# Recurrent-gate and first query-tile scheduling: statistics matmul, activation-engine evacuation order, and the GpSimd gate product

A Trainium2 kernel in raw Bass, reviewed for correctness before it was run.

## The reference

~~~python
import math
import jax, jax.numpy as jnp
from jax import lax
import numpy as np
D_MODEL = 1024
BATCH = 1
SEQ = 512
DEPTH = 1
D_RNN = 1024
N_RNN_BLOCKS = 8
RNN_BLOCK = D_RNN // N_RNN_BLOCKS
CONV_WIDTH = 4
LRU_C = 8.0
HEAD_DIM = 64
N_Q_HEADS = 16
N_KV_HEADS = 4
Q_PER_KV = N_Q_HEADS // N_KV_HEADS
D_ATTN = N_Q_HEADS * HEAD_DIM
D_KV = N_KV_HEADS * HEAD_DIM
WINDOW = 128
BLOCK = 128
ROPE_DIM = HEAD_DIM // 4
ROPE_THETA = 500000.0
NORM_EPS = 1e-6
OFF_RNN_X = 0
OFF_RNN_G = OFF_RNN_X + D_RNN
OFF_Q = OFF_RNN_G + D_RNN
OFF_K = OFF_Q + D_ATTN
OFF_V = OFF_K + D_KV
OFF_ATTN_G = OFF_V + D_KV
OFF_MERGE_R = OFF_ATTN_G + D_ATTN
OFF_MERGE_A = OFF_MERGE_R + D_MODEL
D_IN = OFF_MERGE_A + D_MODEL
def rms_norm(x, g):
    xf = x.astype(jnp.float32)
    y = xf * lax.rsqrt(jnp.mean(xf * xf, axis=-1, keepdims=True) + NORM_EPS)
    return (y * g.astype(jnp.float32)).astype(x.dtype)
def causal_depthwise_conv(u, w, b):
    C = u.shape[-1]
    y = lax.conv_general_dilated(
        u, w.astype(u.dtype)[:, None, :], window_strides=(1,),
        padding=[(CONV_WIDTH - 1, 0)], dimension_numbers=("NWC", "WIO", "NWC"),
        feature_group_count=C)
    return y + b.astype(u.dtype)
def block_diag_linear(u, w, b):
    B, S, _ = u.shape
    ub = u.reshape(B, S, N_RNN_BLOCKS, RNN_BLOCK)
    y = jnp.einsum("bsnc,ncd->bsnd", ub, w.astype(u.dtype))
    return y.reshape(B, S, D_RNN) + b.astype(u.dtype)
def rg_lru(u, w_a, b_a, w_x, b_x, lam):
    r = jax.nn.sigmoid(block_diag_linear(u, w_a, b_a).astype(jnp.float32))
    i = jax.nn.sigmoid(block_diag_linear(u, w_x, b_x).astype(jnp.float32))
    log_a = -LRU_C * r * jax.nn.softplus(-lam.astype(jnp.float32))
    a = jnp.exp(log_a)
    b = jnp.sqrt(-jnp.expm1(2.0 * log_a)) * (i * u.astype(jnp.float32))
    def combine(c1, c2):
        a1, b1 = c1
        a2, b2 = c2
        return a1 * a2, a2 * b1 + b2
    _, h = lax.associative_scan(combine, (a, b), axis=1)
    return h.astype(u.dtype)
def rope_tables(seq_len):
    pos = jnp.arange(seq_len, dtype=jnp.float32)
    inv_freq = ROPE_THETA ** (-jnp.arange(0, ROPE_DIM, 2, dtype=jnp.float32) / ROPE_DIM)
    ang = pos[:, None] * inv_freq[None, :]
    return jnp.cos(ang)[:, None, :], jnp.sin(ang)[:, None, :]
def apply_partial_rope(t, cos, sin):
    half = ROPE_DIM // 2
    c = cos.astype(t.dtype)
    s = sin.astype(t.dtype)
    t1 = t[..., :half]
    t2 = t[..., half:ROPE_DIM]
    rot = jnp.concatenate([t1 * c - t2 * s, t2 * c + t1 * s], axis=-1)
    return jnp.concatenate([rot, t[..., ROPE_DIM:]], axis=-1)
def sliding_window_attention_with_sinks(q, k, v, sinks):
    B, S, _, _ = q.shape
    nb = S // BLOCK
    qb = q.reshape(B, nb, BLOCK, N_KV_HEADS, Q_PER_KV, HEAD_DIM)
    kb = k.reshape(B, nb, BLOCK, N_KV_HEADS, HEAD_DIM)
    vb = v.reshape(B, nb, BLOCK, N_KV_HEADS, HEAD_DIM)
    zeros = jnp.zeros_like(kb[:, :1])
    kw = jnp.concatenate([jnp.concatenate([zeros, kb[:, :-1]], axis=1), kb], axis=2)
    vw = jnp.concatenate([jnp.concatenate([zeros, vb[:, :-1]], axis=1), vb], axis=2)
    scale = 1.0 / math.sqrt(HEAD_DIM)
    scores = jnp.einsum("bnqkgd,bnjkd->bnkgqj", qb, kw).astype(jnp.float32) * scale
    blk = jnp.arange(nb)[:, None, None]
    q_abs = blk * BLOCK + jnp.arange(BLOCK)[None, :, None]
    k_abs = (blk - 1) * BLOCK + jnp.arange(2 * BLOCK)[None, None, :]
    valid = (k_abs <= q_abs) & (q_abs - k_abs < WINDOW) & (k_abs >= 0)
    scores = jnp.where(valid[None, :, None, None, :, :], scores, -jnp.inf)
    sink = sinks.astype(jnp.float32).reshape(N_KV_HEADS, Q_PER_KV)[None, None, :, :, None]
    m = jnp.maximum(jnp.max(scores, axis=-1), sink)
    p = jnp.exp(scores - m[..., None])
    denom = jnp.sum(p, axis=-1) + jnp.exp(sink - m)
    probs = (p / denom[..., None]).astype(v.dtype)
    out = jnp.einsum("bnkgqj,bnjkd->bnqkgd", probs, vw)
    return out.reshape(B, S, D_ATTN)
def first_inputs(seed: int = 0) -> dict:
    key = jax.random.key(seed)
    ks = jax.random.split(key, 17)
    f32 = jnp.float32
    x = jax.random.normal(ks[0], (BATCH, SEQ, D_MODEL), f32)
    norm_g = 1.0 + 0.02 * jax.random.normal(ks[1], (DEPTH, D_MODEL), f32)
    w_in = jax.random.normal(ks[2], (DEPTH, D_MODEL, D_IN), f32) * D_MODEL ** -0.5
    conv_w = jax.random.normal(ks[3], (DEPTH, CONV_WIDTH, D_RNN), f32) * CONV_WIDTH ** -0.5
    conv_b = 0.02 * jax.random.normal(ks[4], (DEPTH, D_RNN), f32)
    lru_w_a = jax.random.normal(ks[5], (DEPTH, N_RNN_BLOCKS, RNN_BLOCK, RNN_BLOCK), f32) * RNN_BLOCK ** -0.5
    lru_b_a = 0.02 * jax.random.normal(ks[6], (DEPTH, D_RNN), f32)
    lru_w_x = jax.random.normal(ks[7], (DEPTH, N_RNN_BLOCKS, RNN_BLOCK, RNN_BLOCK), f32) * RNN_BLOCK ** -0.5
    lru_b_x = 0.02 * jax.random.normal(ks[8], (DEPTH, D_RNN), f32)
    a0 = jax.random.uniform(ks[9], (DEPTH, D_RNN), f32, 0.9, 0.999)
    lru_lambda = jnp.log(a0) - jnp.log1p(-a0)
    attn_sinks = 0.5 * jax.random.normal(ks[10], (DEPTH, N_Q_HEADS), f32)
    w_rnn_out = jax.random.normal(ks[11], (DEPTH, D_RNN, D_MODEL), f32) * D_RNN ** -0.5
    w_attn_out = jax.random.normal(ks[12], (DEPTH, D_ATTN, D_MODEL), f32) * D_ATTN ** -0.5
    w_o = jax.random.normal(ks[13], (DEPTH, D_MODEL, D_MODEL), f32) * D_MODEL ** -0.5
    final_norm_g = 1.0 + 0.02 * jax.random.normal(ks[14], (D_MODEL,), f32)
    return {"x": x, "norm_g": norm_g, "w_in": w_in, "conv_w": conv_w, "conv_b": conv_b,
            "lru_w_a": lru_w_a, "lru_b_a": lru_b_a, "lru_w_x": lru_w_x, "lru_b_x": lru_b_x,
            "lru_lambda": lru_lambda, "attn_sinks": attn_sinks, "w_rnn_out": w_rnn_out,
            "w_attn_out": w_attn_out, "w_o": w_o, "final_norm_g": final_norm_g}
def first_block(x, norm_g, w_in, conv_w, conv_b, lru_w_a, lru_b_a, lru_w_x, lru_b_x,
              lru_lambda, attn_sinks, w_rnn_out, w_attn_out, w_o, final_norm_g):
    B, S, _ = x.shape
    cos, sin = rope_tables(S)
    for l in range(DEPTH):
        h = rms_norm(x, norm_g[l])
        proj = jnp.einsum("bsd,de->bse", h, w_in[l])
        u = proj[..., OFF_RNN_X:OFF_RNN_G]
        g_rnn = proj[..., OFF_RNN_G:OFF_Q]
        q = proj[..., OFF_Q:OFF_K].reshape(B, S, N_Q_HEADS, HEAD_DIM)
        k = proj[..., OFF_K:OFF_V].reshape(B, S, N_KV_HEADS, HEAD_DIM)
        v = proj[..., OFF_V:OFF_ATTN_G].reshape(B, S, N_KV_HEADS, HEAD_DIM)
        g_attn = proj[..., OFF_ATTN_G:OFF_MERGE_R]
        m_rnn = proj[..., OFF_MERGE_R:OFF_MERGE_A]
        m_attn = proj[..., OFF_MERGE_A:D_IN]
        u = causal_depthwise_conv(u, conv_w[l], conv_b[l])
        y_rnn = rg_lru(u, lru_w_a[l], lru_b_a[l], lru_w_x[l], lru_b_x[l], lru_lambda[l]) * jax.nn.silu(g_rnn)
        q = apply_partial_rope(q, cos, sin)
        k = apply_partial_rope(k, cos, sin)
        y_attn = sliding_window_attention_with_sinks(q, k, v, attn_sinks[l]) * jax.nn.silu(g_attn)
        merged = (jax.nn.sigmoid(m_rnn) * jnp.einsum("bsr,rd->bsd", y_rnn, w_rnn_out[l])
                  + jax.nn.sigmoid(m_attn) * jnp.einsum("bsa,ad->bsd", y_attn, w_attn_out[l]))
        x = x + jnp.einsum("bsd,de->bse", merged, w_o[l])
    return rms_norm(x, final_norm_g)
DEPTH_2 = 2
N_MIXERS = 2
N_HEADS = 16
GROUP = N_HEADS // N_KV_HEADS
IDX_HEADS = 8
IDX_DIM = 64
TOPK_MAX = 256
Q_BLOCK = 128
ROPE_THETA_2 = 10000.0
CONV_WIDTH_2 = 3
FFN_HIDDEN = int(math.ceil(8 * D_MODEL / 3 / 256) * 256)
N_A = (DEPTH_2 + 1) // 2
N_B = DEPTH_2 // 2
Q_COLS = N_HEADS * HEAD_DIM
K_COLS = N_KV_HEADS * HEAD_DIM
V_COLS = N_KV_HEADS * HEAD_DIM
QI_COLS = IDX_HEADS * IDX_DIM
KI_COLS = IDX_DIM
WI_COLS = IDX_HEADS
ATTN_IN_COLS = Q_COLS + K_COLS + V_COLS + QI_COLS + KI_COLS + WI_COLS
def _rmsnorm(x, g):
    xf = x.astype(jnp.float32)
    y = xf * lax.rsqrt(jnp.mean(xf * xf, axis=-1, keepdims=True) + NORM_EPS)
    return (y * g.astype(jnp.float32)).astype(x.dtype)
def _layernorm(x, g, b):
    xf = x.astype(jnp.float32)
    mu = jnp.mean(xf, axis=-1, keepdims=True)
    var = jnp.mean(jnp.square(xf - mu), axis=-1, keepdims=True)
    y = (xf - mu) * lax.rsqrt(var + NORM_EPS)
    return (y * g.astype(jnp.float32) + b.astype(jnp.float32)).astype(x.dtype)
def _rope(x, pos):
    d = x.shape[-1]
    half = d // 2
    inv_freq = ROPE_THETA_2 ** (-(jnp.arange(half, dtype=jnp.float32) * 2.0 / d))
    ang = pos.astype(jnp.float32)[..., None] * inv_freq
    cos = jnp.cos(ang)[:, :, None, :]
    sin = jnp.sin(ang)[:, :, None, :]
    xf = x.astype(jnp.float32)
    x1, x2 = xf[..., :half], xf[..., half:]
    out = jnp.concatenate([x1 * cos - x2 * sin, x2 * cos + x1 * sin], axis=-1)
    return out.astype(x.dtype)
def _dsa_mixer(h, positions, w_in, q_norm_g, k_norm_g, idx_k_ln_g, idx_k_ln_b, w_out):
    Bn, T, _ = h.shape
    proj = h @ w_in
    o0 = 0
    q = proj[..., o0:o0 + Q_COLS].reshape(Bn, T, N_HEADS, HEAD_DIM); o0 += Q_COLS
    k = proj[..., o0:o0 + K_COLS].reshape(Bn, T, N_KV_HEADS, HEAD_DIM); o0 += K_COLS
    v = proj[..., o0:o0 + V_COLS].reshape(Bn, T, N_KV_HEADS, HEAD_DIM); o0 += V_COLS
    qi = proj[..., o0:o0 + QI_COLS].reshape(Bn, T, IDX_HEADS, IDX_DIM); o0 += QI_COLS
    ki = proj[..., o0:o0 + KI_COLS]; o0 += KI_COLS
    wi = proj[..., o0:o0 + WI_COLS]
    q = _rope(_rmsnorm(q, q_norm_g), positions)
    k = _rope(_rmsnorm(k, k_norm_g), positions)
    qi = _rope(qi, positions)
    ki = _rope(_layernorm(ki, idx_k_ln_g, idx_k_ln_b)[:, :, None, :], positions)[:, :, 0, :]
    wi = wi * (IDX_HEADS ** -0.5 * IDX_DIM ** -0.5)
    topk = min(TOPK_MAX, T // 4)
    n_blk = T // Q_BLOCK
    key_idx = jnp.arange(T)
    scale = HEAD_DIM ** -0.5
    def to_blocks(a):
        return jnp.moveaxis(a.reshape(Bn, n_blk, Q_BLOCK, *a.shape[2:]), 1, 0)
    def block_fn(args):
        qb, qib, wib, start = args
        t_idx = start + jnp.arange(Q_BLOCK)
        s = jnp.einsum('bqhd,bsd->bqhs', qib, ki)
        score = jnp.einsum('bqhs,bqh->bqs', jax.nn.relu(s), wib).astype(jnp.float32)
        causal = key_idx[None, :] <= t_idx[:, None]
        score = jnp.where(causal[None], score, -jnp.inf)
        _, sel = lax.top_k(score, topk)
        sel_ok = sel <= t_idx[None, :, None]
        kg = jax.vmap(lambda a, i: a[i])(k, sel)
        vg = jax.vmap(lambda a, i: a[i])(v, sel)
        qg = qb.reshape(Bn, Q_BLOCK, N_KV_HEADS, GROUP, HEAD_DIM)
        logits = jnp.einsum('bqgrd,bqkgd->bqgrk', qg, kg).astype(jnp.float32) * scale
        logits = jnp.where(sel_ok[:, :, None, None, :], logits, -1e30)
        p = jax.nn.softmax(logits, axis=-1).astype(vg.dtype)
        o = jnp.einsum('bqgrk,bqkgd->bqgrd', p, vg)
        return o.reshape(Bn, Q_BLOCK, N_HEADS * HEAD_DIM)
    starts = jnp.arange(n_blk) * Q_BLOCK
    o = lax.map(block_fn, (to_blocks(q), to_blocks(qi), to_blocks(wi), starts))
    o = jnp.moveaxis(o, 0, 1).reshape(Bn, T, N_HEADS * HEAD_DIM)
    return o @ w_out
def _short_conv_mixer(h, w_in, conv_w, w_out):
    proj = h @ w_in
    b_gate, c_gate, u = jnp.split(proj, 3, axis=-1)
    z = c_gate * u
    z = lax.conv_general_dilated(
        z, conv_w[:, None, :].astype(z.dtype),
        window_strides=(1,), padding=[(CONV_WIDTH_2 - 1, 0)],
        dimension_numbers=('NWC', 'WIO', 'NWC'),
        feature_group_count=z.shape[-1])
    return (b_gate * z) @ w_out
def _swiglu(h, w_gate, w_up, w_down):
    return (jax.nn.silu(h @ w_gate) * (h @ w_up)) @ w_down
def second_inputs(seed: int = 0) -> dict:
    key = jax.random.key(seed)
    ks = jax.random.split(key, 20)
    D = D_MODEL
    def nrm(k, shape, s):
        return jax.random.normal(k, shape, dtype=jnp.float32) * s
    x = nrm(ks[0], (BATCH, SEQ, D), 1.0)
    c = nrm(ks[1], (BATCH, D), 1.0)
    positions = (jnp.arange(SEQ, dtype=jnp.int32)[None, :]
                 + jax.random.randint(ks[2], (BATCH, 1), 0, 1024, dtype=jnp.int32))
    ada_w = nrm(ks[3], (DEPTH_2, D, 6 * D), 0.5 * D ** -0.5)
    ada_b = nrm(ks[4], (DEPTH_2, 6 * D), 0.02)
    norm1_g = 1.0 + nrm(ks[5], (DEPTH_2, D), 0.02)
    norm2_g = 1.0 + nrm(ks[6], (DEPTH_2, D), 0.02)
    attn_w_in = nrm(ks[7], (N_A, D, ATTN_IN_COLS), D ** -0.5)
    attn_q_norm_g = 1.0 + nrm(ks[8], (N_A, HEAD_DIM), 0.02)
    attn_k_norm_g = 1.0 + nrm(ks[9], (N_A, HEAD_DIM), 0.02)
    idx_k_ln_g = 1.0 + nrm(ks[10], (N_A, IDX_DIM), 0.02)
    idx_k_ln_b = nrm(ks[11], (N_A, IDX_DIM), 0.02)
    attn_w_out = nrm(ks[12], (N_A, N_HEADS * HEAD_DIM, D), (N_HEADS * HEAD_DIM) ** -0.5)
    conv_w_in = nrm(ks[13], (N_B, D, 3 * D), D ** -0.5)
    conv_w = nrm(ks[14], (N_B, CONV_WIDTH_2, D), CONV_WIDTH_2 ** -0.5)
    conv_w_out = nrm(ks[15], (N_B, D, D), D ** -0.5)
    ffn_w_gate = nrm(ks[16], (DEPTH_2, D, FFN_HIDDEN), D ** -0.5)
    ffn_w_up = nrm(ks[17], (DEPTH_2, D, FFN_HIDDEN), D ** -0.5)
    ffn_w_down = nrm(ks[18], (DEPTH_2, FFN_HIDDEN, D), FFN_HIDDEN ** -0.5)
    return {"x": x, "c": c, "positions": positions,
            "ada_w": ada_w, "ada_b": ada_b, "norm1_g": norm1_g, "norm2_g": norm2_g,
            "attn_w_in": attn_w_in, "attn_q_norm_g": attn_q_norm_g,
            "attn_k_norm_g": attn_k_norm_g, "idx_k_ln_g": idx_k_ln_g,
            "idx_k_ln_b": idx_k_ln_b, "attn_w_out": attn_w_out,
            "conv_w_in": conv_w_in, "conv_w": conv_w, "conv_w_out": conv_w_out,
            "ffn_w_gate": ffn_w_gate, "ffn_w_up": ffn_w_up, "ffn_w_down": ffn_w_down}
def second_block(x, c, positions, ada_w, ada_b, norm1_g, norm2_g,
              attn_w_in, attn_q_norm_g, attn_k_norm_g, idx_k_ln_g, idx_k_ln_b, attn_w_out,
              conv_w_in, conv_w, conv_w_out, ffn_w_gate, ffn_w_up, ffn_w_down):
    c_act = jax.nn.silu(c)
    for i in range(DEPTH_2):
        mod = c_act @ ada_w[i] + ada_b[i]
        sh1, sc1, g1, sh2, sc2, g2 = [m[:, None, :] for m in jnp.split(mod, 6, axis=-1)]
        h = _rmsnorm(x, norm1_g[i]) * (1.0 + sc1) + sh1
        if i % N_MIXERS == 0:
            j = i // N_MIXERS
            y = _dsa_mixer(h, positions, attn_w_in[j], attn_q_norm_g[j], attn_k_norm_g[j],
                           idx_k_ln_g[j], idx_k_ln_b[j], attn_w_out[j])
        else:
            j = i // N_MIXERS
            y = _short_conv_mixer(h, conv_w_in[j], conv_w[j], conv_w_out[j])
        x = x + g1 * y
        h = _rmsnorm(x, norm2_g[i]) * (1.0 + sc2) + sh2
        x = x + g2 * _swiglu(h, ffn_w_gate[i], ffn_w_up[i], ffn_w_down[i])
    return x
def setup_inputs(seed=0):
    out = dict(first_inputs(seed))
    for name, value in second_inputs(seed + 1).items():
        if name != "x":
            out[name + "_2"] = value
    return out
def reference(
    x, norm_g, w_in, conv_w, conv_b, lru_w_a, lru_b_a, lru_w_x, lru_b_x, lru_lambda, attn_sinks,
    w_rnn_out, w_attn_out, w_o, final_norm_g, c_2, positions_2, ada_w_2, ada_b_2, norm1_g_2,
    norm2_g_2, attn_w_in_2, attn_q_norm_g_2, attn_k_norm_g_2, idx_k_ln_g_2, idx_k_ln_b_2,
    attn_w_out_2, conv_w_in_2, conv_w_2, conv_w_out_2, ffn_w_gate_2, ffn_w_up_2, ffn_w_down_2,
):
    x = first_block(
        x, norm_g, w_in, conv_w, conv_b, lru_w_a, lru_b_a, lru_w_x, lru_b_x, lru_lambda,
        attn_sinks, w_rnn_out, w_attn_out, w_o, final_norm_g,
    )
    return second_block(
        x, c_2, positions_2, ada_w_2, ada_b_2, norm1_g_2, norm2_g_2, attn_w_in_2,
        attn_q_norm_g_2, attn_k_norm_g_2, idx_k_ln_g_2, idx_k_ln_b_2, attn_w_out_2, conv_w_in_2,
        conv_w_2, conv_w_out_2, ffn_w_gate_2, ffn_w_up_2, ffn_w_down_2,
    )
_drawn_inputs = setup_inputs
def setup_inputs(seed=0):
    import zlib
    import numpy as np
    out = dict(_drawn_inputs(seed))
    spreads = {}
    factors = {'norm_g': 7.012,
     'conv_b': 3.225,
     'lru_b_a': 8.0,
     'lru_b_x': 8.0,
     'attn_sinks': 8.0,
     'norm1_g_2': 4.044,
     'norm2_g_2': 6.439,
     'attn_q_norm_g_2': 8.0,
     'attn_k_norm_g_2': 8.0,
     'idx_k_ln_g_2': 8.0,
     'idx_k_ln_b_2': 8.0}
    for name, (base, spread) in spreads.items():
        noise = np.random.default_rng([zlib.crc32(name.encode()), seed]).standard_normal(out[name].shape)
        drawn = base * np.exp(spread * noise) if base else spread * noise
        out[name] = __import__('jax').numpy.asarray(drawn.astype(out[name].dtype))
    for name, factor in factors.items():
        out[name] = (out[name] * factor).astype(out[name].dtype)
    return out
~~~

## The kernel before

This version passed the check below.

Parts that the change does not touch are left out, as marked.

~~~python
from contextlib import ExitStack, contextmanager
import math
import numpy as np
import concourse.bass as bass
from concourse import mybir
F32 = mybir.dt.float32
F32R = mybir.dt.float32r
I32 = mybir.dt.int32
ACT = mybir.ActivationFunctionType
ALU = mybir.AluOpType
AXX = mybir.AxisListType.X
P = 128
S = 512
KC = 8
NB = S // P
BIG = KC * S
HD = 64
NKV = 4
TILE = KC * P
HALF = TILE // 2
FFN_CHUNKS = 22
FFN_GROUPS = [8, 8, 6]
EPS = 1e-6
SCALE = HD ** -0.5
NEG = -1e30
TAKEN = -3e38
NRL = 5
TOPK = 128
CST = {}
# ... lines 30 to 34 left out
CST_COLS = _at
PRM = {}
# ... lines 37 to 42 left out
PRM_COLS = _at
# ... lines 44 to 105 left out
FILL = [[("gr", 0), ("gr", 1)], [("gr", 2), ("gr", 3)], [("ga", 2), ("ga", 3)], [("gr", 4), ("gr", 5)],
        [("gr", 6), ("gr", 7)], [("ga", 4), ("ga", 5)], [("ga", 6), ("ga", 7)]] + \
       [[("mr", j), ("R", j)] for j in range(8)]
T_U, T_Q, T_K, T_V, T_GA, T_FILL = 0, 8, 16, 18, 20, 22
T_MA = T_FILL + 2 * len(FILL)
T_WO = T_MA + 16
# ... lines 112 to 114 left out
T_CONV = T_FFN0 + 2 * FFN_CHUNKS + 24
T_CONVB = T_CONV + 16
T_CO = T_CONVB + 8
T_FFN1 = T_CO + 8
T_END = T_FFN1 + 2 * FFN_CHUNKS + 24
ADA_W = KC * P
ADA_COLS = 6 * KC
ADA_AT = {t: a for a, t in enumerate(range(T_FILL, T_WO + 2))}
ADA_MA = ADA_AT[T_MA]
# ... lines 124 to 156 left out
def build(nc, x, stream, ada, crow, lru_w, prm, cst, rope1, pos, out):
    with ExitStack() as ctx:
# ... lines 159 to 167 left out
        X = at("X", BIG, unit[0])
        H_hi = at("H_hi", BIG, unit[1], F32R)
        H_lo = at("H_lo", BIG, unit[2], F32R)
        U = at("U", BIG, unit[3])
        MG = at("MG", BIG, unit[3])
        MG_hi = at("MG_hi", BIG, unit[3], F32R)
        R = at("R", BIG, unit[4])
        YR_hi = at("YR_hi", BIG, unit[4], F32R)
        MG_lo = at("MG_lo", BIG, unit[4], F32R)
        Q = at("Q", BIG, unit[5])
        YA_hi = at("YA_hi", BIG, unit[5], F32R)
        I = at("I", BIG, unit[6])
        YR_lo = at("YR_lo", BIG, unit[6], F32R)
        LW = at("LW", 2 * KC * P, unit[7])
        T = at("T", BIG, unit[7])
        GA = at("GA", BIG, unit[7])
        YA_lo = at("YA_lo", BIG, unit[7], F32R)
        QI = at("QI", 4 * S, unit[3])
        BIAS = at("BIAS", 4 * S, unit[3] + BIG * 2)
        SB2 = at("SB2", 2 * 4 * S, unit[4])
        PT2 = at("PT2", 4 * S, unit[6])
        RL = at("RL", NRL * S, unit[6] + S * 8)
        WORK = at("WORK", S, unit[6] + S * 28)
        SCALL = at("SCALL", 3 * S, unit[7])
# ... lines 192 to 194 left out
        ZC = at("ZC", BIG, unit[3])
        B_hi = at("B_hi", BIG, unit[4], F32R)
        B_lo = at("B_lo", BIG, unit[5], F32R)
        RAW = at("RAW", 4 * TILE)
        W_hi = at("W_hi", 4 * HALF, dt=F32R)
        W_lo = at("W_lo", 4 * HALF, dt=F32R)
        KD = at("KD", NKV * S)
        V = at("V", NB * 2 * P)
        AW = at("AW", 4 * ADA_W)
        CROW = at("CROW", ADA_W)
        CS = at("CS", CST_COLS)
        PR = at("PR", PRM_COLS)
        MOD = at("MOD", 2 * 48)
        MODR = at("MODR", 2 * 48)
        MODQ = at("MODQ", 4)
        COL = at("COL", 96)
        SM = at("SM", 64)
        roped = cursor[0]
        ROPE = at("ROPE", 2 * S)
# ... lines 214 to 216 left out
        KI = at("KI", S, sb1)
        WIS = at("WIS", S, sb1 + S * 4)
        WI = at("WI", NB * 8, sb1 + S * 8)
        XC = at("XC", S, sb1 + S * 12)
        SQ = at("SQ", 2 * S, unit[7] + S * 24)
        QR = at("QR", 3 * S, unit[4])
        QN = at("QN", 3 * S, unit[4] + S * 12)
        RAB = at("RAB", 2 * S, unit[6])
        SS = at("SS", S, unit[7] + S * 20)
        ssg = cursor[0]
        SSG = at("SSG", S)
        YT2 = at("YT2", 4 * P, ssg)
        VC = at("VC", 2 * 24)
        VK = at("VK", 3 * 24)
        VQ = at("VQ", 3 * 64 + 32)
        HALF_NEG = at("HALF_NEG", 1)
# ... lines 233 to 238 left out
        SPR = at("SPR", 4 * P, sb1)
        YT = at("YT", 2 * P)
        LQ = G1
        assert cursor[0] <= nc.sbuf_usable_end, (cursor[0], nc.sbuf_usable_end)
        ps = [ctx.enter_context(nc.psum_tensor(f"bank{b}", [P, S], F32)) for b in range(8)]
        def sem(name):
            return ctx.enter_context(nc.semaphore(name))
# ... lines 246 to 263 left out
        rows_out, u_raw = sem("rows_out"), sem("u_raw")
        u_done, gate_mm, gate_out = sem("u_done"), sem("gate_mm"), sem("gate_out")
        b2_done, root_b = sem("b2_done"), sem("root_b")
        ta_done, iu_done, states_done = sem("ta_done"), sem("iu_done"), sem("states_done")
        qraw, rot_mm, rope_done, v_done = sem("qraw"), sem("rot_mm"), sem("rope_done"), sem("v_done")
        x1_zero, half_in = sem("x1_zero"), [sem(f"half_in{k}") for k in range(3)]
# ... lines 270 to 296 left out
        SPN = COL[:, 0:8]
# ... lines 298 to 306 left out
        STEPS = att_steps(1) + att_steps(2)
        PT_COUNT = [0]
# ... lines 309 to 314 left out
        def _(sp):
# ... lines 316 to 350 left out
            for t in range(0, T_FFN0):
                if t == T_QKV2 + 13:
                    keys_across(0)
                    keys_across(1)
                if T_Q < t <= T_Q + 10:
                    swap_halves(t - T_Q - 1)
                raw(Tile(t + 4))
                if t == 1:
                    sp.dma_start(LW[:], lru_w).then_inc(lru_in, 16)
                if t == 4:
                    sp.dma_start(CROW[:], crow).then_inc(crow_in, 16)
                    sp.dma_start(ROPE[:], rope1).then_inc(rope_in, 16)
                if T_Q <= t < T_Q + 4:
                    ada_load(t - T_Q, t - T_Q, False)
                if t in ADA_AT:
                    ada_load(ADA_AT[t] % 4, ADA_AT[t] + 4)
# ... lines 367 to 387 left out
        def _(pe):
# ... lines 389 to 447 left out
            def square_sums(z, parts, last, need=None):
                pe.wait_ge(*(need or ((sq_done, 8 * z + 8) if last else (ss_step, 8 * z + 8 - len(parts)))))
                for i, squares in enumerate(parts):
                    for n in range(NB):
                        c = 4 * i + n
# ... lines 453 to 486 left out
            def gates(i):
                j = U_ORDER[i]
                pe.wait_ge(u_done, i + 1)
                if i:
                    pe.wait_ge(gate_out, 2 * i)
                else:
                    pe.wait_ge(lru_in, 16)
                    pe.wait_ge(u_raw, 2)
                pe.matmul(ps[3][:], LW[:, j * P:(j + 1) * P], ch(U, j), start=True, stop=True)
                pe.matmul(ps[4][:], LW[:, (KC + j) * P:(KC + j + 1) * P], ch(U, j),
                          start=True, stop=True).then_inc(gate_mm, 1)
            def qk(s, heads=range(4)):
                g, n, keys = STEPS[s]
# ... lines 500 to 542 left out
                    if c == 3:
                        pe.wait_ge(pt_dve, 2 * (s - 28) + 1)
                    for h in range(4):
                        src = (s % 2) * 4 * width + h * w + c * P
                        to = (h % 2 * 2 + h // 2) * P
                        mm = pe.transpose(ps[banks[c]][:, to:to + P], SB[:, src:src + P], cs("ident"))
                    mm.then_inc(pt_mm, 1)
            def pv(s):
                g, n, keys = STEPS[s]
                PT = PT1 if s < 16 else PT2
                if 0 < s <= 16:
                    pe.wait_ge(yy_done, s)
                elif s > 16:
                    pe.wait_ge(yt_out, s - 16)
                if s >= 16:
                    pe.wait_ge(spread_out, s - 15)
                for c, kb in enumerate(keys):
                    if s < 28:
                        pe.wait_ge(pt_out, PT_OUT(s) + c + 1)
                    else:
                        pe.wait_ge((pt_dve, pt_out)[c // 2], (2 * (s - 28), PT_OUT(s))[c // 2] + c % 2 + 1)
                    at_col = kb * 2 * P + V_ORDER[s // 16][g] * HD
                    for odd in range(2):
                        mm = pe.matmul(ps[6][odd * HD:(odd + 1) * HD, 0:2 * P], V[:, at_col:at_col + HD],
                                       PT[:, c * S + odd * 2 * P:c * S + (odd + 1) * 2 * P],
                                       start=(c == 0), stop=(c == len(keys) - 1))
                mm.then_inc(pv_mm, 1)
            def first_sums():
                pe.wait_ge(consts_in, 16)
                pe.wait_ge(ss_step, 7)
                for n in range(NB):
                    mm = pe.matmul(ps[4][:, n:n + 1], SS[:, n * P:(n + 1) * P], cs("sel_all"), start=True, stop=True)
                mm.then_inc(stat_mm, 1)
            def raw_chunk(tile, dst, k):
                if k % 4 == 0:
                    pe.wait_ge(lo_done, tile.n * 2 + k // 4 + 1)
                c = ((2 * tile.slot + k // 4) % 4) * HALF + (k % 4) * P
                wh, wl = W_hi[:, c:c + P], W_lo[:, c:c + P]
                pe.wait_ge(raw_hi_done, k + 1)
                pe.matmul(dst[:], wh, ch(YA_hi, k), start=(k == 0), stop=False)
                pe.matmul(dst[:], wl, ch(YA_hi, k), start=False, stop=False)
                pe.wait_ge(raw_lo_done, k + 1)
                mm = pe.matmul(dst[:], wh, ch(YR_lo, k), start=False, stop=(k == KC - 1))
                if tile.n == 0 and k % 4 == 3:
                    mm.then_inc(used, 1)
                if tile.n == 1 and k == 7:
                    mm.then_inc(used, 2)
            pe.sem_inc(bank_free[0], 2)
            pe.sem_inc(bank_free[1], 1)
            busy(20, None)
            for ks in ((0, 1), (2,), (3,), (4,), (5,), (6,)):
                for k in ks:
                    raw_chunk(Tile(0), ps[5], k)
                for k in ks:
                    raw_chunk(Tile(1), ps[6], k)
            raw_chunk(Tile(0), ps[5], 7)
            first_sums()
            raw_chunk(Tile(1), ps[6], 7)
            busy(3, None)
            pe.wait_ge(rinv_done, 1)
            stat_rows(16, 2).then_inc(stat_mm, 1)
            busy(5, None)
            linear_pair(2, 0)
            for t, (mid, end) in ((4, (None, 0)), (5, (None, 1)), (6, (2, 3)), (7, (4, 5)), (T_Q, (6, 7))):
                linear(Tile(t), H_hi, H_lo, between=lambda k: gates(mid) if k == 3 and mid is not None else None)
                gates(end)
            for c in range(1, 10):
                linear(Tile(T_Q + c), H_hi, H_lo)
            values(Tile(T_V))
            for _ in range(8):
                pe.matmul(ps[7][:], H_hi[:, 0:P], ch(H_hi, 0), start=True, stop=True)
            pe.wait_ge(rope_done, 10)
            qk(0)
            linear(Tile(T_GA), H_hi, H_lo)
            linear(Tile(T_GA + 1), H_hi, H_lo)
            qk(1)
            def filler(t, kind, j):
                if kind == "R":
                    linear(Tile(t), YR_hi, YR_lo, first=(lambda k: (a_lo_done, k + 1)) if j == 0 else None)
                else:
                    linear(Tile(t), H_hi, H_lo)
            def last_step(k):
                if k == 2:
                    turn_probs(15)
                if k == 5:
                    pv(15)
            for s in range(16):
                pair = FILL[s] if s < len(FILL) else []
                if pair:
                    filler(T_FILL + 2 * s, *pair[0])
                if s == 15:
                    linear(Tile(T_MA), H_hi, H_lo, between=last_step)
                    break
                turn_probs(s)
                if s < 14:
                    qk(s + 2)
                if pair:
                    filler(T_FILL + 2 * s + 1, *pair[1])
                if s == 0:
                    pe.wait_ge(v_done, 2)
                pv(s)
            def ma_body(i):
                for q in range(1 if isinstance(i, int) else 0, 4):
                    tile = Tile(T_MA + q, i)
                    if q % 2 == 0:
                        linear(tile, H_hi, H_lo)
                    else:
                        linear(tile, YA_hi, YA_lo,
                               first=(lambda k: (y_lo_done, 16)) if q == 1 and isinstance(i, int) else None)
            ma_body(0)
            with pe.Fori(1, 4) as i:
                ma_body(i)
# ... lines 655 to 772 left out
            linear_pair(T_QKV2, 1)
            for c, body in enumerate((in_qi1, in_qi2, in_qi3, in_k0, in_k1)):
                linear(Tile(T_QKV2 + 2 + c), H_hi, H_lo, between=body, own=c > 0)
            index(1, 7)
# ... lines 777 to 848 left out
        def _(act):
# ... lines 850 to 901 left out
            for k in range(KC):
                if k == 2:
                    split_hi(Tile(3), (1,))
                if k == 5:
                    split_hi(Tile(4), (0,))
                act.wait_ge(t1_done, k + 1)
                act.copy(ch(H_hi, k), ch(G1, k % 2)).then_inc(h_hi_done, 1)
            act.copy(SS[:, :], ps[2][:]).then_inc(rows_out, 1)
            def gates_out(i):
                j = U_ORDER[i]
                act.wait_ge(gate_mm, i + 1)
                act.activation(ch(R, j), ps[3][:], ACT.Sigmoid, bias=pr("b_a", j)).then_inc(gate_out, 1)
                act.activation(ch(I, j), ps[4][:], ACT.Sigmoid, bias=pr("b_x", j)).then_inc(gate_out, 1)
            def u_out(t):
                tile = Tile(t)
                ready(tile)
                bank = ps[PAIR_BANK if t == 2 else tile.bank]
                act.copy(ch(Q, t), bank[:]).then_inc(u_raw, 1)
                act.activation(ch(U, t), bank[:], ACT.Identity, scale=pr("conv_w", 24 + t),
                               bias=pr("conv_b", t)).then_inc(u_raw, 1)
                if t > 2:
                    act.wait_ge(u_raw, 2 * (t - 1))
                    act.sem_inc(bank_free[tile.bank], 1)
            split_hi(Tile(4), (1,))
            u_out(2)
            u_out(3)
            split_hi(Tile(5))
            for t, todo in ((4, (0,)), (5, (1, 2)), (6, (3, 4)), (7, (5,))):
                u_out(t)
                if t < 7:
                    split_hi(Tile(t + 2))
                for i in todo:
                    gates_out(i)
            def evac1(c):
                tile = Tile(T_Q + c)
                ready(tile)
                if c >= 3:
                    act.wait_ge(rope_done, c - 2)
                act.copy(ch(QR1, c % 3), ps[tile.bank][:]).then_inc(qraw, 1)
                act.wait_ge(qraw, c + 1)
                act.sem_inc(bank_free[tile.bank], 1)
            def roots_b(j0, j1):
                for j in range(j0, j1):
                    act.wait_ge(b2_done, j + 1)
                    act.activation(ch(T, j), ch(T, j), ACT.Sqrt).then_inc(root_b, 1)
            def tanh_exp(j):
                act.wait_ge(prm_done, 4)
                act.activation(ch(T, j), ch(R, j), ACT.Tanh, scale=SPN[:, j:j + 1]).then_inc(ta_done, 1)
                act.wait_ge(ta_done, 3 * j + 1)
                act.activation(ch(R, j), ch(R, j), ACT.Exp, scale=COL[:, 72 + j:73 + j]).then_inc(ta_done, 1)
                if j >= 2:
                    act.wait_ge(b2_done, j - 1)
                act.wait_ge(ta_done, 3 * j + 2)
                act.activation(ch(LQ, j % 2), ch(R, j), ACT.Square).then_inc(ta_done, 1)
            for c in range(10):
                if c < 9:
                    split_hi(Tile(T_Q + c + 1))
                if c == 9:
                    split_hi(Tile(T_V + 1), (0,))
                if c == 0:
                    gates_out(6)
                    gates_out(7)
                    act.wait_ge(gate_out, 16)
                if c < 8:
                    tanh_exp(c)
                evac1(c)
                if c == 8:
                    split_hi(Tile(T_V))
            def values_out(tile, v):
                ready(tile.next())
                for b in range(2):
                    act.copy(V[:, b * S:(b + 1) * S], ps[b][:]).then_inc(v_done, 1)
                for b in range(2):
                    act.wait_ge(v_done, v + b + 1)
                    act.sem_inc(bank_free[b], 1)
            split_hi(Tile(T_V + 1), (1,))
            roots_b(0, 8)
            split_hi(Tile(T_GA), (0,))
            values_out(Tile(T_V), 0)
            split_hi(Tile(T_GA), (1,))
            def exps(s):
                g, n, keys = STEPS[s]
                w = len(keys) * P
                SB, width = (SB1, 2 * P) if s < 16 else (SB2, S)
                m = (s % 2) * 24
                act.wait_ge(negm_done, s + 1)
                for h in range(4):
                    a = (s % 2) * 4 * width + h * w
                    if s < 16:
                        act.activation(SB[:, a:a + w], SB[:, a:a + w], ACT.Exp, bias=SM[:, m + 4 + h:m + 5 + h],
                                       accum_out=SM[:, m + 8 + h:m + 9 + h]).then_inc(exp_done, 1)
                    else:
                        act.activation(SB[:, a:a + w], SB[:, a:a + w], ACT.Exp, bias=SM[:, m + 4 + h:m + 5 + h],
                                       scale=q_scale(n, 4 * g + h),
                                       accum_out=SM[:, m + 8 + h:m + 9 + h]).then_inc(exp_done, 1)
                if s < 16:
                    act.activation(SM[:, m + 12:m + 16], SM[:, m + 12:m + 16], ACT.Exp).then_inc(exp_done, 1)
            def probs_out(s, chunks=None):
                g, n, keys = STEPS[s]
                PT = PT1 if s < 16 else PT2
                banks = PT_BANKS[s // 16]
                if s:
                    act.wait_ge(pv_mm, s)
                for c in range(0 if s < 28 else 2, len(keys)) if chunks is None else chunks:
                    act.wait_ge(pt_mm, PT_COUNT[s] + c + 1)
                    act.copy(ch(PT, c), ps[banks[c]][:]).then_inc(pt_out, 1)
            def y_region(t, s):
                g, n, _ = STEPS[s]
                return t[:, :].rearrange("p (k t) -> p k t", t=S)[:, 2 * g:2 * g + 2, n * P:(n + 1) * P]
            def spread_copy(s):
                act.wait_ge(spread_mm, s - 15)
                if s > 17:
                    act.wait_ge(yt_out, s - 17)
                act.copy(SPR[:, (s % 2) * 2 * P:(s % 2 + 1) * 2 * P], ps[6][:, 2 * P:4 * P]).then_inc(spread_out, 1)
            def heads_hi(s):
                if s < 16:
                    act.wait_ge(yy_done, s + 1)
                    heads = YT[:, :]
                else:
                    act.wait_ge(yt_out, s - 15)
                    heads = YT2[:, (s % 2) * 2 * P:(s % 2 + 1) * 2 * P]
# ... lines 1023 to 1233 left out
                                split_hi(Tile(t0 + q + 1, i))
                    elif layer == 0:
                        residual_squares(t0, c0)
                    else:
                        for q in range(7):
                            split_hi(Tile(t0 + q + 1))
            ffn(T_FFN0, 0, 24, 32)
            root(4, 1)
            norm_hi(3, lambda k: mod(1, 0, k), Tile(T_CONV + 2))
            pair_body(T_CONV, 0, ACT.Copy, 24 + 22, None, 24 + 22, True)
            with act.Fori(1, 4) as i:
                pair_body(T_CONV, i, ACT.Copy, 24 + 22, None, 24 + 22)
            with act.Fori(0, 2) as i:
                for q in range(4):
                    split_hi(Tile(T_CONVB + q + 1, i))
                    product_hi(ch(B_hi, i * 4 + q), i * 4 + (24 + 22 + 8 + q), q % 2)
            residual_squares(T_CO, 40)
            root(5, 1)
            norm_hi(4, lambda k: mod(1, 3, k), Tile(T_FFN1 + 2))
            ffn2_p = 24 + 22 + 8 + 8
            pn = ffn2_p
            fnn = 24 + 22 + 8
            for kind, t0, bodies, _ in ffn_parts(T_FFN1, 1):
                if kind[0] == "gu":
                    if kind[1] == 0:
                        pair_body(t0, 0, ACT.Silu, pn, A_hi[0], fnn, True)
                    with act.Fori(1 if kind[1] == 0 else 0, bodies) as i:
                        pair_body(t0, i, ACT.Silu, pn, A_hi[kind[1] % 2], fnn)
                    pn += 2 * bodies
                    fnn += 2 * bodies
                elif kind[1] < 2:
                    with act.Fori(0, bodies) as i:
                        for q in range(4):
                            split_hi(Tile(t0 + q + 1, i))
                else:
                    for q in range(7):
                        split_hi(Tile(t0 + q + 1))
        @block.gpsimd
        def _(pool):
            pool.memset(MG_hi[:, 0:S].bitcast(F32), 1.0).then_inc(ones_done, 1)
            pool.memset(HALF_NEG[:, 0:1], -0.5).then_inc(pool_chain, 1)
            for x in QX1[:2]:
                pool.memset(x[:, :], 0.0).then_inc(pool_chain, 1)
            pool.memset(QX1[2][:, :], 0.0).then_inc(x1_zero, 1)
            pool.wait_ge(pool_chain, 3)
            def low_half(tile, half):
                sl = (2 * tile.slot + half) % 4
                pool.wait_ge(hi_done, tile.n * 2 + (half + 1))
                c = tile.slot * TILE + half * HALF
                w = slice(sl * HALF, (sl + 1) * HALF)
                pool.tensor_tensor(W_lo[:, w], RAW[:, c:c + HALF], W_hi[:, w], ALU.subtract).then_inc(lo_done, 1)
            pool.wait_ge(lo_done, 6)
            for t in range(3, T_Q + 1):
                for half in range(2):
                    low_half(Tile(t), half)
            for j in range(KC):
                pool.wait_ge(gate_out, 2 * KC)
                pool.wait_ge(u_done, j + 1)
                pool.tensor_tensor(ch(I, j), ch(I, j), ch(U, j), ALU.mult).then_inc(iu_done, 1)
            def power(i):
                pool.wait_ge(head_var, i + 1)
                if i < 3:
                    v, r = VK[:, 24 * i:24 * i + 8], VK[:, 24 * i + 8:24 * i + 16]
                else:
                    c, n = Q_PARTS[i - 3]
                    v, r = VQ[:, 64 + c:64 + c + n], VQ[:, c:c + n]
                pool.tensor_tensor(r, v, HALF_NEG[:, 0:1].to_broadcast([P, r.shape[1]]), ALU.pow).then_inc(head_pow, 1)
            def index_sum(h):
                u, w = 12 + h, S
                dst = SCALL[:, 2 * S:3 * S]
                pool.wait_ge(relu_done, u + 1)
                rl, wcol = RL[:, (u % NRL) * S:(u % NRL) * S + w], WI[:, 24 + h:25 + h]
                if h == 0:
                    pool.tensor_scalar(dst, rl, wcol, None, ALU.mult).then_inc(relu_used, 1)
                else:
                    pool.tensor_scalar(rl, rl, wcol, None, ALU.mult).then_inc(sum_step, 1)
                    pool.wait_ge(sum_step, h)
                    pool.wait_ge(relu_used, u)
                    pool.tensor_tensor(dst, dst, rl, ALU.add).then_inc(relu_used, 1)
                if h == 7:
                    pool.wait_ge(relu_used, u + 1)
                    pool.tensor_tensor(dst[:, w - P:w], dst[:, w - P:w], cs("mask_diag"), ALU.add).then_inc(sum_step, 1)
            def times_cosine(i):
                pool.wait_ge(head_in, i + 1)
                pool.wait_ge(rope_done, 10 + i - 1)
                pool.tensor_tensor(ch(QR, i % 2), ch(QN, (i + 1) % 3), ROPE[:, 0:S], ALU.mult).then_inc(q_cos, 1)
            power(0)
            power(1)
            power(2)
            pool.wait_ge(kd_done, 2)
            for i in range(6, 14):
                if i in (11, 13):
                    power(3 if i == 11 else 4)
                if i >= 10:
                    times_cosine(i)
                if i < 10:
                    index_sum(2 * (i - 6))
                    times_cosine(i)
                    index_sum(2 * (i - 6) + 1)
            power(5)
            def y_region(t, s):
                g, n, _ = STEPS[s]
                return t[:, :].rearrange("p (k t) -> p k t", t=S)[:, 2 * g:2 * g + 2, n * P:(n + 1) * P]
            for s in range(16, 31):
                pool.wait_ge(y_hi_done, s + 1)
                heads = YT2[:, (s % 2) * 2 * P:(s % 2 + 1) * 2 * P].rearrange("p (k t) -> p k t", k=2)
                pool.tensor_tensor(y_region(YA2_lo, s), heads, y_region(YA_hi, s), ALU.subtract).then_inc(y_lo_done, 1)
        @block.vector
        def _(dve):
            chain = Tally(dve_chain)
            def link(ins):
                chain.up(ins)
                dve.wait_ge(dve_chain, chain.n)
# ... lines 1347 to 1419 left out
            def decay_columns():
# ... lines 1421 to 1428 left out
                for odd in (15, 13, 11, 9, 7, 5, 3, 1):
                    link(dve.scalar_tensor_tensor(out=acc, in0=acc, scalar=1.0 / odd, in1=s2 if odd > 1 else s_,
                                                  op0=ALU.add, op1=ALU.mult))
                link(dve.tensor_scalar(COL[:, 72:80], COL[:, 72:80], 0.0, 8.0, ALU.max, ALU.mult))
                link(dve.scalar_tensor_tensor(out=acc, in0=acc, scalar=16.0, in1=COL[:, 72:80], op0=ALU.mult, op1=ALU.add))
                dve.tensor_scalar(COL[:, 72:80], acc, -1.0, None, ALU.mult).then_inc(prm_done, 2)
            def raw_lo(k):
                dve.wait_ge(raw_hi_done, k + 1)
                dve.scalar_tensor_tensor(out=ch(YR_lo, k), in0=ch(X, k), scalar=pr("norm_g", k), in1=ch(YA_hi, k),
                                         op0=ALU.mult, op1=ALU.subtract).then_inc(raw_lo_done, 1)
            def add_square(k):
                dve.wait_ge(sq_done, k + 1)
                if k > 1:
                    dve.wait_ge(ss_step, k - 1)
                dve.tensor_tensor(SS[:, :], ch(R, 0) if k == 1 else SS[:, :], ch(R, k), ALU.add).then_inc(ss_step, 1)
            split_lo(Tile(0), (0,))
            raw_lo(0)
            split_lo(Tile(0), (1,))
            raw_lo(1)
            add_square(1)
            split_lo(Tile(1), (0,))
            raw_lo(2)
            add_square(2)
            split_lo(Tile(1), (1,))
            for k in range(3, 7):
                raw_lo(k)
                add_square(k)
            add_square(7)
            raw_lo(7)
            split_lo(Tile(2), (0,))
            variance(0, 1)
            inverse(0, 1)
            split_lo(Tile(2), (1,))
            dve.wait_ge(stat_mm, STAT_ROWS(0))
            norm_lo(0, lambda k: pr("norm_g", k))
            for i, t in enumerate(U_ORDER):
                src = ch(Q, t)
                if t < 2:
                    ready(Tile(1))
                    dve.wait_ge(rows_out, 1)
                    link(dve.tensor_tensor(src, ps[5 + t][:], SS[:, :], ALU.mult))
                    link(dve.tensor_scalar(ch(U, t), src, pr("conv_w", 24 + t), pr("conv_b", t), ALU.mult, ALU.add))
                else:
                    dve.wait_ge(u_raw, 2 * (t - 1))
                for d in (1, 2, 3):
                    dst = U[:, t * S + d:(t + 1) * S]
                    ins = dve.scalar_tensor_tensor(out=dst, in0=src[:, 0:S - d], scalar=pr("conv_w", 8 * (3 - d) + t),
                                                   in1=dst, op0=ALU.mult, op1=ALU.add)
                    if d < 3:
                        link(ins)
                ins.then_inc(u_done, 1)
                if i == 4:
                    decay_columns()
            dve.wait_ge(lo_done, 2 * T_Q + 2)
            def lru_b(j):
                dve.wait_ge(ta_done, 3 * j + 3)
                link(dve.scalar_tensor_tensor(out=ch(T, j), in0=ch(LQ, j % 2), scalar=1.0, in1=ch(T, j),
                                              op0=ALU.add, op1=ALU.mult))
                dve.sem_inc(b2_done, 1)
            def lru_scan(j):
                dve.wait_ge(root_b, j + 1)
                dve.wait_ge(iu_done, j + 1)
                link(dve.tensor_tensor(ch(T, j), ch(T, j), ch(I, j), ALU.mult))
                dve.tensor_tensor_scan(ch(U, j), ch(R, j), ch(T, j), 0.0, ALU.mult, ALU.add).then_inc(states_done, 1)
            def rope1_out(c):
                if c == 0:
                    dve.wait_ge(rope_in, 16)
                dve.wait_ge(half_in[c % 3], 64 * (c // 3 + 1))
                a, b = ch(QR1, c % 3), QX1[c % 3][:, :]
                dve.tensor_tensor(a, a, ROPE[:, 0:S], ALU.mult)
                link(dve.tensor_tensor(b, b, ROPE[:, S:2 * S], ALU.mult))
                if c < 8:
                    link(dve.tensor_tensor(ch(Q, c), a, b, ALU.add))
                else:
                    add_keys(c - 8, a, b)
                dve.sem_inc(rope_done, 1)
            def add_keys(kc, a, b):
                for half in range(2):
                    rows = slice(64 * half, 64 * half + 64)
                    for other in range(2):
                        to = slice(64 * other, 64 * other + 64)
                        link(dve.tensor_tensor(KD[to, KD_AT(2 * kc + half, other):KD_AT(2 * kc + half, other) + S],
                                               a[rows, :], b[rows, :], ALU.add))
            for c in range(9):
                t = T_Q + c
                split_lo(Tile(t + 1))
                if c > 1:
                    rope1_out(c - 2)
                if c:
                    lru_b(c - 1)
                ada_at(t)
            split_lo(Tile(T_V))
            split_lo(Tile(T_V + 1), (0,))
            rope1_out(7)
            rope1_out(8)
            split_lo(Tile(T_V + 1), (1,))
            lru_scan(0)
            lru_scan(1)
            rope1_out(9)
            split_lo(Tile(T_GA), (0,))
            lru_scan(2)
            split_lo(Tile(T_GA), (1,))
            lru_scan(3)
            lru_scan(4)
            def scores(s):
                g, n, keys = STEPS[s]
                w = len(keys) * P
                m = (s % 2) * 24
                if s >= 2:
                    dve.wait_ge(pt_mm, PT_COUNT[s - 1])
                dve.wait_ge(qk_mm, 4 * s + 4)
                for h in range(4):
                    src = ps[2 + h % 2][:, (h // 2) * 256:(h // 2) * 256 + w]
                    mask = CS[:, CST["mask_diag"][0] - (w - P):CST["mask_diag"][0] + P]
                    a = (s % 2) * 4 * 2 * P + h * w
                    dve.tensor_tensor_reduce(out=SB1[:, a:a + w], in0=src, in1=mask, scale=SCALE,
                                             scalar=pr("sinks", 4 * g + h), op0=ALU.add, op1=ALU.max,
                                             accum_out=SM[:, m + h:m + h + 1]).then_inc(ttr_done, 1)
                dve.wait_ge(ttr_done, 4 * s + 4)
# ... lines 1548 to 1595 left out
            GA_NEED = [2, 4, 6, 8]
# ... lines 1597 to 1649 left out
            A, K, SG = SB1[:, S:2 * S], SB1[:, 2 * S:3 * S], SB1[:, 3 * S:4 * S]
# ... lines 1651 to 1661 left out
            def sine_argument():
                link(dve.tensor_scalar(K, A, math.pi / 2, None, ALU.add))
                link(dve.tensor_scalar(A, A, lim, -lim, ALU.min, ALU.max))
                link(dve.tensor_scalar(SG, A, cs("sin_sign"), None, ALU.mult))
            def cosine_argument():
                link(dve.tensor_scalar(A, K, math.pi, -2 * math.pi, ALU.is_gt, ALU.mult))
                link(dve.tensor_tensor(K, K, A, ALU.add))
                link(dve.tensor_scalar(K, K, lim, -lim, ALU.min, ALU.max))
                dve.sem_inc(xc_done, 1)
            def ma_body(i):
# ... lines 1672 to 1694 left out
            for k in range(KC):
# ... lines 1696 to 1708 left out
                if k == 7:
                    split_lo(Tile(T_WO + 9), (1,))
                for g, sums in enumerate((SS, SSG) if k < 7 else ()):
                    c = 8 + 2 * k + g
                    dve.wait_ge(sq_done, c + 1)
# ... lines 1714 to 1803 left out
            def index_sum(u):
# ... lines 1805 to 1807 left out
                dve.wait_ge(relu_done, u + 1)
                for x, h in enumerate(heads):
                    rl = RL[:, (u % NRL) * S + x * w:(u % NRL) * S + (x + 1) * w]
                    wcol = WI[:, n * 8 + h:n * 8 + h + 1]
# ... lines 1812 to 1821 left out
            def select(rounds):
                for r in range(rounds_done[0], rounds_done[0] + rounds):
# ... lines 1824 to 1826 left out
                    if q == 0 and n == 3:
                        dve.wait_ge(sum_step, 8)
                    link(dve.max(M8, score if q == 0 else work))
                    link(dve.match_replace(work, M8, score if q == 0 else work, TAKEN))
                    if q == TOPK // 8 - 1:
# ... lines 1832 to 1901 left out
            def score(s, h):
# ... lines 1903 to 1909 left out
                dve.tensor_tensor_reduce(out=SB2[:, a:a + w], in0=ps[QK_BANK(s, h)][:, 0:w], in1=BIAS[:, n * S:n * S + w],
                                         scale=1.0, scalar=-3e38, op0=ALU.add, op1=ALU.max,
                                         accum_out=SM[:, m + h:m + h + 1]).then_inc(ttr_done, 1)
            def minus_max(s):
# ... lines 1914 to 2088 left out
TWO_PI_PARTS = []
# ... lines 2090 to 2096 left out
QK_BANKS = (2, 7, 5, 3)
PT_BANKS = ((4, 5), (0, 1, 4, 0))
PAIR_BANK = 3
U_ORDER = (1, 0, 2, 3, 4, 5, 6, 7)
Q_PARTS = ((0, 32), (32, 24), (56, 8))
V_ORDER = ((0, 1, 2, 3), (2, 3, 0, 1))
IDX_UNITS = 20
IDX_PAIRS = ((0, 2), (1, 3), (4, 6), (5, 7))
ROUNDS_Q = [4, 5, 4, 4, 4, 3]
ROUNDS_S = [1, 1, 1, 1, 1, 2, 2, 2, 2, 2, 2]
# ... lines 2107 to 2128 left out
def kernel(**inputs):
# ... lines 2130 to 2167 left out
    put("q_g", np.tile(a["attn_q_norm_g_2"][0], 2)[:, None])
    put("k_g", np.tile(a["attn_k_norm_g_2"][0], 2)[:, None])
    put("ki_g", np.tile(a["idx_k_ln_g_2"][0], 2)[:, None])
    put("ki_b", np.tile(a["idx_k_ln_b_2"][0], 2)[:, None])
# ... lines 2172 to 2181 left out
    for name, arr in arrays.items():
        arrays[name] = arr = np.ascontiguousarray(arr)
        args.append(nc.dram_tensor(name, arr.shape, mybir.dt.from_np(arr.dtype), kind="ExternalInput").ap())
    args.append(nc.dram_tensor("y_t", (P, BIG), F32, kind="ExternalOutput").ap())
# ... lines 2186 to 2189 left out
~~~

## The change

The change tightens the schedule around the RG-LRU gates and the first query tiles. The norm's column sums are issued before the last raw chunk of tile 0, so the variance can start sooner. On the activation engine, query tile 0 is evacuated and tile `T_Q + 2` is split before the last gate pair, which frees the matmul bank and the weight slot earlier. GpSimd multiplies each input gate by its `U` chunk as soon as that gate exists, following `U_ORDER`, and the scan's wait is adapted to that order.

~~~diff
--- before.py
+++ after.py
@@ -594,10 +594,10 @@
                 for k in ks:
                     raw_chunk(Tile(0), ps[5], k)
                 for k in ks:
                     raw_chunk(Tile(1), ps[6], k)
+            first_sums()
             raw_chunk(Tile(0), ps[5], 7)
-            first_sums()
             raw_chunk(Tile(1), ps[6], 7)
             busy(3, None)
             pe.wait_ge(rinv_done, 1)
             stat_rows(16, 2).then_inc(stat_mm, 1)
@@ -953,19 +953,22 @@
                     act.wait_ge(b2_done, j - 1)
                 act.wait_ge(ta_done, 3 * j + 2)
                 act.activation(ch(LQ, j % 2), ch(R, j), ACT.Square).then_inc(ta_done, 1)
             for c in range(10):
-                if c < 9:
+                if c < 9 and c != 1:
                     split_hi(Tile(T_Q + c + 1))
                 if c == 9:
                     split_hi(Tile(T_V + 1), (0,))
                 if c == 0:
                     gates_out(6)
+                    evac1(0)
+                    split_hi(Tile(T_Q + 2))
                     gates_out(7)
                     act.wait_ge(gate_out, 16)
                 if c < 8:
                     tanh_exp(c)
-                evac1(c)
+                if c:
+                    evac1(c)
                 if c == 8:
                     split_hi(Tile(T_V))
             def values_out(tile, v):
                 ready(tile.next())
@@ -1285,11 +1288,11 @@
             pool.wait_ge(lo_done, 6)
             for t in range(3, T_Q + 1):
                 for half in range(2):
                     low_half(Tile(t), half)
-            for j in range(KC):
-                pool.wait_ge(gate_out, 2 * KC)
-                pool.wait_ge(u_done, j + 1)
+            for i, j in enumerate(U_ORDER):
+                pool.wait_ge(gate_out, 2 * i + 2)
+                pool.wait_ge(gate_mm, i + 1)
                 pool.tensor_tensor(ch(I, j), ch(I, j), ch(U, j), ALU.mult).then_inc(iu_done, 1)
             def power(i):
                 pool.wait_ge(head_var, i + 1)
                 if i < 3:
@@ -1486,9 +1489,9 @@
                                               op0=ALU.add, op1=ALU.mult))
                 dve.sem_inc(b2_done, 1)
             def lru_scan(j):
                 dve.wait_ge(root_b, j + 1)
-                dve.wait_ge(iu_done, j + 1)
+                dve.wait_ge(iu_done, max(j + 1, 2))
                 link(dve.tensor_tensor(ch(T, j), ch(T, j), ch(I, j), ALU.mult))
                 dve.tensor_tensor_scan(ch(U, j), ch(R, j), ch(T, j), 0.0, ALU.mult, ALU.add).then_inc(states_done, 1)
             def rope1_out(c):
                 if c == 0:
~~~

## The check

The check is the build for the chip, then a run in the instruction-level simulator with its race detector on. The run must end, and the outputs must be finite and agree with the reference within bounds. The ways it can end:

A. it passes
B. a data race: two accesses to the same memory (SBUF, PSUM or DRAM) that nothing orders, a PSUM bank conflict among them
C. a semaphore race: a wait that different increments can meet, or an increment or clear that is not ordered with a wait and can change what the wait sees
D. deadlock or hang: instructions wait on each other for ever, whether the build finds the cycle, the simulator stops, or the run times out
E. NaN or inf turns up in an output or on the way
F. wrong values: finite, but they differ from the reference by more than the check allows
G. a read of memory that was never written or still holds another tile's data, or an access out of bounds
H. the build refuses the kernel: no space, an operand or instruction that the hardware rules do not allow, or a check of the builder such as low-precision accumulation
I. the chip stops the program with an error

## The review, before the run

**`first_sums` moved ahead of chunk 7.**
- It waits for `ss_step` 7. VectorE runs `add_square(7)` before `raw_lo(7)`, and the old `raw_chunk(Tile(0), ps[5], 7)` already waited for `raw_lo_done` 8. That wait therefore already implied the seventh sum, so no new cycle arises through VectorE or ScalarE.
- The sums go to `ps[4]`, while the open accumulation groups are in `ps[5]` and `ps[6]`. `SS` is not overwritten until ScalarE's `rows_out` copy, which comes after the statistics.
- `stat_mm` gets the same increments in the same order.
- One new edge exists: tile 0's second `used` increment now also follows `consts_in`. It would hang only if the constants were loaded behind something that needs that increment. The visible SP loop loads `LW`, `CROW` and `ROPE` but no constants, so that load belongs to an omitted part, most likely the prelude.

**ScalarE order at c = 0.** It is now split 9, `gates_out(6)`, `evac1(0)`, split 10, `gates_out(7)`.
- `evac1(0)` needs `linear(Tile(8))`, in which PE issues `gates(6)` after chunk 3. That needs `u_done` 7 and `gate_out` 12, and `gates_out(5)` has already supplied the latter. `gates(7)` comes after the linear, so the evacuation does not depend on `gates_out(7)`.
- Split 10 reuses tile 8's halves of `W_hi`, which are finished once that linear is complete. `raw(Tile(10))` is issued by SP at t = 6, before any `swap_halves`.
- The splits still run 9, 10, 11, and so on: c = 1 is skipped and c = 2 does `T_Q + 3`. `hi_done` counts keep their meaning. `evac1` runs exactly once per c.
- `gates(7)` waits for `gate_out` 14, which `gates_out(6)` supplies earlier in ScalarE's order. There is no cycle.

**`T` over `LW`.** Both start at `unit[7]`, and `tanh_exp(0)` overwrites weights that the gates read. `act.wait_ge(gate_out, 16)` still stands before it, so all eight gate pairs are finished.

**`QR1[0]` written earlier.**
- Its allocation is not shown. It coexists with `T`, `LQ`, `R`, `I`, `U` and `Q`, so it cannot share their live storage.
- Completion of the linear carries `u_done` 7, hence `norm_lo`, `decay_columns` (i == 4) and all convolutions but the last. That last one touches only chunk 7 of `Q` and `U`.
- The `QX1[0]` memset stays ordered before the half-swap DMA: Pool waits for `pool_chain` 3, then raises `lo_done`, which PE needs before `qraw` can rise.

**GpSimd product.**
- For step i, `gate_out` 2i+2 means both sigmoids of `U_ORDER[i]` are written.
- `gate_mm` i+1 follows PE's wait for `u_done` i+1, so that `U` chunk is complete and PE has read it.
- At j = 0 the old `u_done` j+1 named chunk 1 and not chunk 0; the blanket wait for 16 covered that. The new indices pair correctly on their own.
- Pool's low halves for tiles 3 to 8 still come first. Nothing before the product waits for `iu_done`.

**`lru_scan`.**
- Products now complete in order 1, 0, 2, 3, and so on. Scan 0 needs two completions, and `max(j + 1, 2)` gives 2. Scan 1 gives 2; scan j ≥ 2 gives j+1.
- A plain j+1 would have let scan 0 read an unmultiplied `I[0]`; this is handled.
- The scan overwrites `U[j]` only after Pool and PE have read it.

**PSUM banks.** `gates` reuses `ps[3]` and `ps[4]` only after `gate_out` 2i. Bank 0 is released only after `qraw` confirms the copy. The bank rule in the Trainium skill's "PSUM — Partial Sum Buffer" page is kept by these semaphores.

**Semaphores and numerics.** `gate_out`, `gate_mm`, `iu_done` and `qraw` each have one incrementing engine, in program order. Operands and arithmetic are unchanged, with no new shapes or dtypes.

The least trusted place is the early `evac1(0)`, because `QR1`'s storage is not visible; next is the omitted `consts_in` load.

Chances: A 0.90, B 0.04, C 0.01, D 0.025, E 0.003, F 0.01, G 0.005, H 0.005, I 0.002.

Forecast: A.

## The result

The version passed the check. It also gave the right result on a Trainium2 chip.

## Which parts matter

Each of these was run through the same check:

- the change without its part at lines 598 to 599 (from `raw_chunk(Tile(0), ps[5], 7)`) of the kernel before: passed the check
- the change without its part at lines 1289 to 1291 (from `for j in range(KC):`) of the kernel before: passed the check
- the change without its part at lines 1490 to 1490 (from `dve.wait_ge(iu_done, j + 1)`) of the kernel before: failed with a data race ("RaceCondition: Single-core race (core 0) / READ(I_60) without proper synchronization with prior op WRITE(I_60) which is Pool instruction #24, but this READ is only synchronized with Pool instructions through #23. / Prior Instruction I-11978 :  PL TensorTensor wait:S[gate_mm]>=2 out=[dt.float32@I_60_set:[[4096, 128], [1, 512]]] in=[dt.float32@I_60_set:[[4096, 128], [1, 512]], dt.float32@U_52_set:[[4096, 128], [1, 512]]] op=AluOpType.mult  update:S[iu_done]++1")

## Why

The change moves work earlier in three places. In each, a wait still covers the data that the moved work touches.

**Products against scans.** A run bears directly on this place. GpSimd now follows `U_ORDER = (1, 0, 2, 3, 4, 5, 6, 7)`, so `iu_done` 1 means that chunk 1 is multiplied, and `iu_done` 2 means that chunks 1 and 0 are. `lru_scan(0)` reads `ch(I, 0)` and therefore needs 2. `max(j + 1, 2)` gives 2, 2, 3, 4 and so on.

With that line left at `dve.wait_ge(iu_done, j + 1)`, the check stopped with a data race. The prior write carries `wait:S[gate_mm]>=2`. Since the new wait is `gate_mm` i + 1, that is i = 1, the product of chunk `U_ORDER[1]` = 0. The read was "only synchronized with Pool instructions through #23", which is one product short.

With the old GpSimd loop kept and the new scan wait in place, the version passed. In ascending order, a wait of `max(j + 1, 2)` is never less than j + 1. So the new wait suits both orders, while the new order does not suit the old wait.

**Inputs of the product.**
- ScalarE raises `gate_out` twice per gate pair, in `U_ORDER`. A value of 2i + 2 therefore covers the `ch(I, j)` of the same i.
- PE issues `pe.wait_ge(u_done, i + 1)` before the matmuls that raise `gate_mm` to i + 1. The `U` chunk is then complete and PE has read it.
- `iu_done` passes this on to the scan, which overwrites `ch(U, j)`.
- The new counts name the right chunk only in `U_ORDER`: over `range(KC)`, at j = 0, `gate_out` 2 by itself covers only chunk 1. This is not run.

**ScalarE at c = 0.** PE issues `gates(6)` inside tile 8's linear and `gates(7)` after it.
- `gates(6)` needs `gate_out` 12, which `gates_out(5)` completes earlier. Tile 8 can therefore finish, and `evac1(0)` does not wait on `gates_out(7)`.
- `gates(7)` needs 14, which `gates_out(6)` supplies before `evac1(0)` in ScalarE's order.
- Had tile 9's evacuation stood before `gates_out(6)`, ScalarE would wait for a tile that PE reaches only after `gates(7)`, and that gate needs `gates_out(6)`: a deadlock. This is not run.
- The guard `c != 1` keeps each tile split once, in the order 9, 10, 11. Without it tile 10 would be split twice and `hi_done` would no longer match tile numbers. This is not run.
- `act.wait_ge(gate_out, 16)` still precedes `tanh_exp(0)`. `LW` holds 2 × 8 × 128 = 2048 columns, so `T` chunks 0 to 3 lie over it, and all gates have finished reading by then.

**First sums.** VectorE runs `add_square(7)` before `raw_lo(7)`. The wait for `ss_step` 7 was therefore already implied by the last raw chunk's wait for `raw_lo_done` 8. The sums go to `ps[4]`, while the open groups are in `ps[5]` and `ps[6]`. The Trainium skill's "PSUM — Partial Sum Buffer" page says that a group's first matmul clears the accumulate state of its whole bank in the quadrants it writes, so sums placed in `ps[5]` would have spoiled the open sum there. That is not run. The version without this move passed, so both positions pass the check.

The ScalarE reordering was not left out on its own. The storage of `QR1` and the body of `split_hi` are in omitted lines, so for them the evidence is the passing runs that contain the reordering: the whole and the two partial versions that passed. No timing is shown, so the evidence does not say whether the new order is faster.

## On a chip

The result states that this version also gave the right output on a Trainium2 chip, so that question is closed for the run reported. Nothing shown tells how many runs were made or how long they took.

## The review in hindsight

The forecast was right. The deciding step was counting `iu_done` in the new product order: "Scan 0 needs two completions, and `max(j + 1, 2)` gives 2." The review added that "A plain j+1 would have let scan 0 read an unmultiplied `I[0]`", and the run with that line left as it was before failed there, as a data race on `I_60`.

The second sound step was following PE's order of `gates(6)`, the rest of tile 8 and `gates(7)` against ScalarE's order. That closed the deadlock question for the early `evac1(0)` with the values 12 and 14.

The argument that `ss_step` 7 was already implied by `raw_lo_done` 8 also holds, and both positions of `first_sums` passed.

The two places left open, `QR1`'s storage and the loading of the constants, lie in omitted lines. They were marked as doubts and not assumed safe, and B and D, the endings such faults would most likely take, got the largest chances after A. No real flaw stands out.

## What to carry to other kernels

When a producer loop is reordered, a consumer's count may no longer name the same item. List the completion order and compute, for each consumer, the position of the item it reads. Here one swapped pair at the front was enough for a race when the old j + 1 was kept. When a blanket wait is replaced by per-item waits, check each input of the item separately, transitive waits included.
